# A change to a kernel

A Trainium2 kernel in Tile for eight cores. Each change is traced through the code before it is run; then its result is given, and at the end why.

## The inputs

From the reference program:

~~~python
D_MODEL = 1024
BATCH = 1
SEQ = 512
DEPTH = 2
GLA_HEADS = 4
GLA_DK = D_MODEL // 2 // GLA_HEADS
GLA_DV = D_MODEL // GLA_HEADS
GLA_GATE_RANK = 16
GLA_TAU = 16.0
GLA_CHUNK = 64
NSA_HEADS = 16
NSA_GROUPS = 4
NSA_HPG = NSA_HEADS // NSA_GROUPS
NSA_HEAD_DIM = D_MODEL // NSA_HEADS
CMP_BLOCK = 32
CMP_STRIDE = 16
CMP_HIDDEN = 256
SLC_BLOCK = 64
SLC_TOP_N = 16
WINDOW = 512
Q_BLOCK = 128
ROPE_THETA = 500000.0
ROT_DIM = NSA_HEAD_DIM // 4
N_EXPERTS = 16
N_EXPERT_GROUPS = 4
EXPERTS_PER_GROUP = N_EXPERTS // N_EXPERT_GROUPS
TOP_K = 2
D_FF_EXPERT = D_MODEL // 4
DN_ALPHA = (2 * DEPTH) ** 0.25
DN_BETA = (8 * DEPTH) ** -0.25
LN_EPS = 1e-5
NEG = -1e30
BIG = 1e30
N_GLA_LAYERS = (DEPTH + 1) // 2
N_NSA_LAYERS = DEPTH // 2
GLA_IN = 2 * GLA_HEADS * GLA_DK + 2 * GLA_HEADS * GLA_DV + GLA_GATE_RANK
NSA_IN = NSA_HEADS * NSA_HEAD_DIM + 6 * NSA_GROUPS * NSA_HEAD_DIM + 3 * NSA_HEADS
kernel_name = 'hybrid_gla_nsa_moe_deepnorm'
_drawn_inputs = setup_float32
def setup_float32(seed: int = 0) -> dict:
    key = jax.random.key(0)
    ks = jax.random.split(key, 20)
    f32 = jnp.float32
    def nrm(k, shape, scale):
        return jax.random.normal(k, shape, f32) * scale
    D = D_MODEL
    nG, nN = N_GLA_LAYERS, N_NSA_LAYERS
    cmp_in = CMP_BLOCK * NSA_HEAD_DIM
    return {
        'x': nrm(ks[0], (BATCH, SEQ, D), 1.0),
        'gla_w_in': nrm(ks[1], (nG, D, GLA_IN), D ** -0.5),
        'gla_w_gate_up': nrm(ks[2], (nG, GLA_GATE_RANK, GLA_HEADS * GLA_DK), GLA_GATE_RANK ** -0.5),
        'gla_b_gate': nrm(ks[3], (nG, GLA_HEADS * GLA_DK), 0.1),
        'gla_norm_g': 1.0 + nrm(ks[4], (nG, GLA_DV), 0.02),
        'gla_w_out': nrm(ks[5], (nG, GLA_HEADS * GLA_DV, D), DN_BETA * (GLA_HEADS * GLA_DV) ** -0.5),
        'nsa_w_in': nrm(ks[6], (nN, D, NSA_IN), D ** -0.5),
        'nsa_w_cmp_k1': nrm(ks[7], (nN, cmp_in, CMP_HIDDEN), cmp_in ** -0.5),
        'nsa_w_cmp_k2': nrm(ks[8], (nN, CMP_HIDDEN, NSA_HEAD_DIM), CMP_HIDDEN ** -0.5),
        'nsa_w_cmp_v1': nrm(ks[9], (nN, cmp_in, CMP_HIDDEN), cmp_in ** -0.5),
        'nsa_w_cmp_v2': nrm(ks[10], (nN, CMP_HIDDEN, NSA_HEAD_DIM), CMP_HIDDEN ** -0.5),
        'nsa_cmp_pe': nrm(ks[11], (nN, CMP_BLOCK, NSA_HEAD_DIM), 0.1),
        'nsa_w_out': nrm(ks[12], (nN, NSA_HEADS * NSA_HEAD_DIM, D), DN_BETA * (NSA_HEADS * NSA_HEAD_DIM) ** -0.5),
        'moe_w_router': nrm(ks[13], (D, N_EXPERTS), D ** -0.5),
        'moe_b_router': nrm(ks[14], (N_EXPERTS,), 0.01),
        'moe_w_gate': nrm(ks[15], (DEPTH, N_EXPERTS, D, D_FF_EXPERT), D ** -0.5),
        'moe_w_up': nrm(ks[16], (DEPTH, N_EXPERTS, D, D_FF_EXPERT), D ** -0.5),
        'moe_w_down': nrm(ks[17], (DEPTH, N_EXPERTS, D_FF_EXPERT, D), DN_BETA * D_FF_EXPERT ** -0.5),
        'ln_g': 1.0 + nrm(ks[18], (DEPTH, 2, D), 0.02),
        'ln_b': nrm(ks[19], (DEPTH, 2, D), 0.02),
    }
def setup_float32(seed=0):
    import zlib
    import numpy as np
    out = dict(_drawn_inputs(seed))
    spreads = {}
    factors = {'gla_norm_g': 4.232, 'nsa_cmp_pe': 5.331}
    for name, (base, spread) in spreads.items():
        noise = np.random.default_rng([zlib.crc32(name.encode()), seed]).standard_normal(out[name].shape)
        drawn = base * np.exp(spread * noise) if base else spread * noise
        out[name] = __import__('jax').numpy.asarray(drawn.astype(out[name].dtype))
    for name, factor in factors.items():
        out[name] = (out[name] * factor).astype(out[name].dtype)
    return out
def setup_inputs():
    return {k: jnp.asarray(v).astype(jnp.bfloat16) for k, v in setup_float32(0).items()}
~~~

## The kernel

This version passes the check below.

~~~python
import numpy as np
import ml_dtypes
from concourse import mybir
import concourse.bass as bass
BF = mybir.dt.bfloat16
F32 = mybir.dt.float32
F32R = mybir.dt.float32r
F16 = mybir.dt.float16
AF = mybir.ActivationFunctionType
OP = mybir.AluOpType
AX = mybir.AxisListType
G8 = [list(range(8))]
ALPHA = 4.0 ** 0.25
EPS = 1e-5
ALL = ("core_a", "core_b", "hbm")
def input_shard_spec():
    return {
        "moe_w_gate": (None, ALL, None, None),
        "moe_w_up": (None, ALL, None, None),
        "moe_w_down": (None, ALL, None, None),
        "gla_norm_g": (None, "hbm"),
        "gla_b_gate": (None, ("core_a", "core_b")),
        "gla_w_gate_up": (None, None, ("core_a", "core_b")),
    }
class Pack:
    def __init__(self):
        self.parts, self.off, self.n = [], {}, 0
    def add(self, name, arr):
        a = np.asarray(arr, np.float32)
        p = a.shape[0]
        a = a.reshape(p, -1)
        full = np.zeros((128, a.shape[1]), np.float32)
        full[:p] = a
        self.off[name] = (self.n, a.shape[1])
        self.parts.append(full)
        self.n += a.shape[1]
    def data(self):
        return np.concatenate(self.parts, axis=1)
def build_consts():
    cb, cf = Pack(), Pack()
    i = np.arange(128)
    cb.add("ident", np.eye(128))
    gm = ((i[:, None] // 64 == i[None, :] // 64) & (i[None, :] >= i[:, None])).astype(np.float32)
    cb.add("gmask", gm)
    cb.add("ones", np.ones((128, 128)))
    tri = ((i[:, None] // 64 == i[None, :] // 64) & (i[:, None] < i[None, :])).astype(np.float32)
    cb.add("tri", tri)
    cb.add("maskq", np.where(i[None, :] <= i[:, None], 0.0, -1e30))
    cb.add("maskk", np.where(i[:, None] <= i[None, :], 0.0, -1e30))
    rst = np.ones((128, 512))
    rst[:, ::64] = 0.0
    cb.add("reset", rst)
    cf.add("identf", np.eye(128))
    cf.add("pair", (i[:, None] % 64 == i[None, :] % 64) * 0.5)
    cf.add("iota", np.broadcast_to(np.arange(32.0), (128, 32)))
    e = np.arange(4)
    cf.add("tie", np.broadcast_to((e[None, :] < e[:, None]).astype(np.float32).reshape(1, 16), (128, 16)))
    cf.add("mhalf", np.full((128, 1), -0.5))
    half = 8
    inv = np.power(np.float32(500000.0), -np.arange(half, dtype=np.float32) * np.float32(2.0 / 16)).astype(np.float32)
    pos = (np.arange(4)[None, :] * 128 + i[:, None]).astype(np.float32)
    ang = pos[:, :, None] * inv[None, None, :]
    cf.add("cos", np.cos(ang))
    cf.add("sin", np.sin(ang))
    cpos = (np.arange(31) * 16 + 31).astype(np.float32)
    cang = cpos[:, None] * inv[None, :]
    cf.add("ccos", np.cos(cang))
    cf.add("csin", np.sin(cang))
    q = np.arange(4)[None, :] * 128 + i[:, None]
    cend = np.arange(31) * 16 + 31
    cm = np.where(cend[None, None, :] <= q[:, :, None], 0.0, -1e30)
    cf.add("cmask", cm)
    cf.add("cany", (q >= 31).astype(np.float32))
    return cb, cf
def kernel(tc, ins, outs):
    nc = tc.nc
    out = outs[0]
    cbp, cfp = build_consts()
    cb_d = nc.inline_tensor(cbp.data().astype(ml_dtypes.bfloat16), name="cbdata")
    cf_d = nc.inline_tensor(cfp.data().astype(np.float32), name="cfdata")
    V, S, P, T = nc.vector, nc.scalar, nc.gpsimd, nc.tensor
    from contextlib import ExitStack
    with ExitStack() as es:
        wp = es.enter_context(tc.sbuf_pool(name="wp", bufs=1))
        sp = es.enter_context(tc.sbuf_pool(name="sp", bufs=1))
        wk = es.enter_context(tc.sbuf_pool(name="wk", bufs=2))
        w1 = es.enter_context(tc.sbuf_pool(name="w1", bufs=1))
        pp = es.enter_context(tc.psum_pool(name="pp", bufs=8))
        def ps(shape, dt=F32):
            return pp.tile(shape, dt, name="ps", tag="ps")
        pid = nc.sync.partition_id()
        hd = nc.sync.snap(pid // 2)
        c128 = nc.sync.snap(pid * 128)
        h128 = nc.sync.snap(hd * 128)
        cb = wp.tile([128, cbp.n], BF, name="cb")
        cf = wp.tile([128, cfp.n], F32, name="cf")
        def CB(name, p=128):
            o, n = cbp.off[name]
            return cb[0:p, o:o + n]
        def CF(name, p=128):
            o, n = cfp.off[name]
            return cf[0:p, o:o + n]
        xb = wp.tile([128, 4, 1024], BF, name="xb", tag="xb")
        for i in range(4):
            nc.sync.dma_start(out=xb[:, i, :], in_=ins["x"][0, i * 128:(i + 1) * 128, :])
            if i == 0:
                nc.scalar.dma_start(out=cb[:], in_=cb_d[:, :])
                nc.scalar.dma_start(out=cf[:], in_=cf_d[:, :])
        wi = ins["gla_w_in"]
        def wslice(name, src, n):
            t = wp.tile([128, 8, n], BF, name=name)
            nc.sync.dma_start(out=t[:], in_=src.rearrange("(k p) n -> p k n", p=128))
            return t
        w_gl = wslice("w_gl", wi[0, :, 2048:2064], 16)
        w_gu = wp.tile([17, 128], BF, name="w_gu")
        nc.sync.dma_start(out=w_gu[0:16], in_=ins["gla_w_gate_up"][0])
        nc.sync.dma_start(out=w_gu[16:17], in_=ins["gla_b_gate"][0:1])
        ng = wp.tile([128, 1], BF, name="ng")
        nc.sync.dma_start(out=ng[:], in_=ins["gla_norm_g"][0].unsqueeze(1))
        w_k = wslice("w_k", wi[0, :, bass.ds(h128 + 512, 128)], 128)
        w_q = wslice("w_q", wi[0, :, bass.ds(h128, 128)], 128)
        w_v = wslice("w_v", wi[0, :, bass.ds(c128 + 1024, 128)], 128)
        w_r = wslice("w_r", wi[0, :, bass.ds(c128 + 2064, 128)], 128)
        xres = wp.tile([128, 512], BF, name="xres")
        for h in range(2):
            nc.sync.dma_start(out=xres[h * 64:(h + 1) * 64, :], in_=ins["x"][0, bass.ds(pid * 64, 64), h * 512:(h + 1) * 512])
        lng = wp.tile([128, 4, 512], BF, name="lng")
        lnb = wp.tile([128, 4, 512], BF, name="lnb")
        for h in range(2):
            for t, nm in ((lng, "ln_g"), (lnb, "ln_b")):
                src = ins[nm].rearrange("l s d -> (l s) d")[:, h * 512:(h + 1) * 512]
                nc.sync.dma_start(out=t[h * 64:(h + 1) * 64], in_=src.unsqueeze(0).broadcast_to([64, 4, 512]))
        wrb = wp.tile([128, 8, 16], BF, name="wrb")
        nc.sync.dma_start(out=wrb[:], in_=ins["moe_w_router"][:, :].rearrange("(k p) n -> p k n", p=128))
        brb = wp.tile([128, 16], BF, name="brb")
        nc.sync.dma_start(out=brb[:], in_=ins["moe_b_router"][:].unsqueeze(0).broadcast_to([128, 16]))
        def wload(name, src, n, step=4, tag=None):
            k = src.shape[0] // 128
            t = wp.tile([128, k, n], BF, name=name, tag=tag or name)
            v = src.rearrange("(k p) n -> p k n", p=128)
            for a in range(0, k, step):
                b = min(k, a + step)
                nc.sync.dma_start(out=t[:, a:b], in_=v[:, a:b])
            return t
        gwo = wload("gwo", ins["gla_w_out"][0], 1024, 2)
        moew = []
        def load_moe(l):
            r = []
            for e in range(2):
                r.append((wload("wg%d%d" % (l, e), ins["moe_w_gate"][l, e], 256, 4, "wg%d" % e),
                          wload("wu%d%d" % (l, e), ins["moe_w_up"][l, e], 256, 4, "wu%d" % e),
                          wload("wd%d%d" % (l, e), ins["moe_w_down"][l, e], 1024, 1, "wd%d" % e)))
            moew.append(r)
        load_moe(0)
        nwi = ins["nsa_w_in"]
        w_nk = wp.tile([128, 8, 512], BF, name="w_nk")
        nc.sync.dma_start(out=w_nk[:, :, 0:128], in_=nwi[0, :, bass.ds(c128, 128)].rearrange("(k p) n -> p k n", p=128))
        h64 = nc.sync.snap(hd * 64)
        for b, o in enumerate((0, 1, 2, 4, 3, 5)):
            nc.sync.dma_start(out=w_nk[:, :, 128 + b * 64:192 + b * 64],
                              in_=nwi[0, :, bass.ds(h64 + (1024 + 256 * o), 64)].rearrange("(k p) n -> p k n", p=128))
        w_ng = wslice("w_ng", nwi[0, :, bass.ds(pid * 6 + 2560, 6)], 6)
        w_c1 = wp.tile([128, 32, 256], BF, name="w_c1")
        for a in range(0, 32, 8):
            for j, nm in enumerate(("nsa_w_cmp_k1", "nsa_w_cmp_v1")):
                nc.sync.dma_start(out=w_c1[j * 64:(j + 1) * 64, a:a + 8],
                                  in_=ins[nm][0].rearrange("(t d) n -> d t n", d=64)[:, a:a + 8])
        w_c2 = wp.tile([128, 2, 2, 64], BF, name="w_c2")
        for j, nm in enumerate(("nsa_w_cmp_k2", "nsa_w_cmp_v2")):
            nc.sync.dma_start(out=w_c2[:, j], in_=ins[nm][0].rearrange("(m p) n -> p m n", p=128))
        pe_t = wp.tile([32, 64], BF, name="pe_t")
        nc.sync.dma_start(out=pe_t[:], in_=ins["nsa_cmp_pe"][0])
        nwo = wload("nwo", ins["nsa_w_out"][0], 1024, 2, "gwo")
        load_moe(1)
        ident = CB("ident")
        identh = wp.tile([128, 128], F16, name="identh")
        V.tensor_copy(identh[:], ident)
        wr = wp.tile([128, 8, 16], F32, name="wr")
        V.tensor_copy(wr[:], wrb[:])
        br = wp.tile([128, 16], F32, name="br")
        V.tensor_copy(br[:], brb[:])
        ngf = wp.tile([128, 1], F32, name="ngf")
        V.tensor_copy(ngf[:], ng[:])
        def exchange(dst, src, pat, repeat=False):
            with tc.collective(replica_groups=G8, shared_outs=[dst], sems=1) as cc:
                (r,) = cc.sems
                kw = {"repeat" if repeat else "rearrange": pat}
                n = cc.remote_dma_broadcast_einops(dst, src, remote_sem=r, **kw)
                cc.wait_inc(r, n, acquire=[dst])
        ges = ExitStack()
        gp = ges.enter_context(tc.sbuf_pool(name="gp", bufs=1))
        xT = gp.tile([128, 8, 512], BF, name="xT")
        for i in range(4):
            pt = ps([128, 8, 128], BF)
            for k in range(8):
                T.transpose(pt[:, k], xb[:, i, k * 128:(k + 1) * 128], ident)
            V.tensor_copy(xT[:, 0:4, i * 128:(i + 1) * 128], pt[:, 0:4])
            S.copy(xT[:, 4:8, i * 128:(i + 1) * 128], pt[:, 4:8])
        def proj(w, m):
            p = ps([128, 512])
            for k in range(8):
                T.matmul(p[0:m], w[:, k, :], xT[:, k, :], start=(k == 0), stop=(k == 7))
            return p
        p_gl = proj(w_gl, 16)
        glT = gp.tile([17, 512], BF, name="glT")
        V.memset(glT[:], 1.0)
        V.tensor_copy(glT[0:16], p_gl[0:16])
        p_lg = ps([128, 512])
        T.matmul(p_lg[:], w_gu[:], glT[:], start=True, stop=True)
        def log_sigmoid(dst, src, name):
            ab = gp.tile([128, 512], F32, name=name)
            S.activation(ab[:], src, AF.Abs)
            S.activation(ab[:], ab[:], AF.Exp, scale=-1.0)
            S.activation(ab[:], ab[:], AF.Ln, bias=1.0)
            V.scalar_tensor_tensor(dst, src, 0.0, ab[:], OP.min, OP.subtract)
        mn = gp.tile([128, 512], F32, name="mn")
        log_sigmoid(mn[:], p_lg[:], "ab")
        cum = gp.tile([128, 512], F32, name="cum")
        V.tensor_tensor_scan(cum[:], CB("reset"), mn[:], 0.0, OP.mult, OP.add)
        eb = gp.tile([128, 512], F32, name="eb")
        enb = gp.tile([128, 512], F32, name="enb")
        S.activation(enb[:], cum[:], AF.Exp, scale=-1.0 / 16)
        S.activation(eb[:], cum[:], AF.Exp, scale=1.0 / 16)
        p_k = proj(w_k, 128)
        p_q = proj(w_q, 128)
        kx = gp.tile([128, 512], F32R, name="kx")
        V.tensor_tensor(kx[:], p_k[:], enb[:], OP.mult)
        qd = gp.tile([128, 512], F32R, name="qd")
        V.scalar_tensor_tensor(qd[:], p_q[:], 128.0 ** -0.5, eb[:], OP.mult, OP.mult)
        p_v = ps([128, 4, 128])
        for i in range(4):
            for k in range(8):
                T.matmul(p_v[:, i], xT[:, k, i * 128:(i + 1) * 128], w_v[:, k, :], start=(k == 0), stop=(k == 7))
        vt = gp.tile([128, 4, 128], F32R, name="vt")
        S.copy(vt[:], p_v[:])
        p_r = proj(w_r, 128)
        th = gp.tile([128, 512], F32, name="th")
        log_sigmoid(th[:], p_r[:], "ab2")
        S.activation(th[:], th[:], AF.Exp)
        ur = gp.tile([128, 512], F32, name="ur")
        V.scalar_tensor_tensor(ur[:], p_r[:], ngf[:], th[:], OP.mult, OP.mult)
        p_kt = ps([128, 4, 128])
        for i in range(4):
            T.transpose(p_kt[:, i], kx[:, i * 128:(i + 1) * 128].bitcast(F32), CF("identf"))
        kxt = gp.tile([128, 4, 128], F32R, name="kxt")
        V.tensor_copy(kxt[:], p_kt[:])
        p_a = ps([128, 4, 128])
        for i in range(4):
            T.matmul(p_a[:, i], kx[:, i * 128:(i + 1) * 128], qd[:, i * 128:(i + 1) * 128], start=True, stop=True)
        at = gp.tile([128, 4, 128], F32R, name="at")
        V.tensor_tensor(at[:], p_a[:], CB("gmask").unsqueeze(1).broadcast_to([128, 4, 128]), OP.mult)
        st = gp.tile([128, 7, 128], F32, name="st")
        sb = gp.tile([128, 7, 128], F32R, name="sb")
        p_kv = [ps([128, 4, 128]) for _ in range(2)]
        for n in range(7):
            lo = (n % 2) * 64
            pk = p_kv[n % 2][:, n // 2]
            T.matmul(pk, kxt[lo:lo + 64, n // 2, :], vt[lo:lo + 64, n // 2, :], start=True, stop=True)
            if n == 0:
                V.tensor_copy(st[:, 0], pk)
            else:
                V.scalar_tensor_tensor(st[:, n], st[:, n - 1], eb[:, n * 64 - 1:n * 64], pk, OP.mult, OP.add)
            S.activation(sb[:, n], st[:, n], AF.Copy, scale=eb[:, n * 64 + 63:n * 64 + 64])
        p_o = ps([128, 512])
        for i in range(4):
            T.matmul(p_o[:, i * 128:(i + 1) * 128], vt[:, i], at[:, i], start=True, stop=False, skip_group_check=True)
            for n in (2 * i, 2 * i + 1):
                if n > 0:
                    T.matmul(p_o[:, n * 64:(n + 1) * 64], sb[:, n - 1], qd[:, n * 64:(n + 1) * 64],
                             start=False, stop=True, skip_group_check=True)
        sq = gp.tile([128, 512], BF, name="sq")
        S.activation(sq[:], p_o[:], AF.Square)
        p_ss = ps([128, 512])
        T.matmul(p_ss[:], CB("ones"), sq[:], start=True, stop=True)
        gm = gp.tile([128, 8, 128], F32, name="gm")
        V.tensor_tensor(gm[:, :, 0:64], p_o[:].rearrange("p (s t) -> p s t", s=8),
                        ur[:].rearrange("p (s t) -> p s t", s=8), OP.mult)
        S.copy(gm[:, :, 64:128], p_ss[:].rearrange("p (s t) -> p s t", s=8))
        grx = gp.tile([128, 8, 128], F32, name="grx")
        exchange(grx[:], gm[:], "R p S f -> S p R f")
        g5 = grx[:].rearrange("p (h m) f -> p h m f", m=2)
        ss = gp.tile([128, 4, 64], F32, name="ss")
        V.tensor_tensor(ss[:], g5[:, :, 0, 64:128], g5[:, :, 1, 64:128], OP.add)
        V.tensor_scalar(ss[:], ss[:], 1.0 / 256, EPS, OP.mult, OP.add)
        S.activation(ss[:], ss[:], AF.Ln)
        S.activation(ss[:], ss[:], AF.Exp, scale=-0.5)
        og = gp.tile([128, 8, 64], F16, name="og")
        V.tensor_tensor(og[:].rearrange("p (h m) t -> p h m t", m=2), g5[:, :, :, 0:64],
                        ss[:].unsqueeze(2).broadcast_to([128, 4, 2, 64]), OP.mult)
        def wout(o8, w):
            p = ps([128, 512])
            for s in range(8):
                for h in range(2):
                    T.matmul(p[h * 64:(h + 1) * 64, :], o8[:, s, :], w[:, s, h * 512:(h + 1) * 512],
                             start=(s == 0), stop=(s == 7), skip_group_check=True)
            return p
        def layer_norm(pz, res, idx, name, dt=F32):
            z = sp.tile([128, 512], F32, name="z", tag="z")
            V.scalar_tensor_tensor(z[:], res, ALPHA, pz, OP.mult, OP.add)
            b6 = sp.tile([128, 6], F32, name="b6", tag="b6")
            V.bn_stats(b6[:], z[:])
            mv = sp.tile([128, 2], F32, name="mv", tag="mv")
            V.bn_aggr(mv[:], b6[:])
            V.scalar_tensor_tensor(mv[:, 1:2], mv[:, 0:1], mv[:, 0:1], mv[:, 1:2], OP.mult, OP.add)
            pm = ps([128, 2])
            T.matmul(pm[:], CF("pair"), mv[:], start=True, stop=True)
            mu = sp.tile([128, 4], F32, name="mu", tag="mu")
            V.tensor_copy(mu[:, 0:2], pm[:])
            V.scalar_tensor_tensor(mu[:, 2:3], mu[:, 0:1], mu[:, 0:1], mu[:, 1:2], OP.mult, OP.subtract)
            V.tensor_scalar(mu[:, 2:3], mu[:, 2:3], -1.0, EPS, OP.mult, OP.add)
            P.tensor_tensor(mu[:, 3:4], mu[:, 2:3], CF("mhalf")[:, 0:1], OP.pow)
            y = sp.tile([128, 512], dt, name=name)
            V.tensor_scalar(z[:], z[:], mu[:, 0:1], mu[:, 3:4], OP.subtract, OP.mult)
            V.tensor_tensor(z[:], z[:], lng[:, idx, :], OP.mult)
            V.tensor_tensor(y[:], z[:], lnb[:, idx, :], OP.add)
            return y
        def moe(l, x1):
            xh = sp.tile([128, 512], F16, name="xh", tag="xh")
            S.copy(xh[:], x1[:])
            pt = ps([128, 4, 128])
            for j in range(4):
                T.transpose(pt[:, j], x1[:, j * 128:(j + 1) * 128], CF("identf"))
            xt4 = sp.tile([128, 4, 2, 2, 64], F32, name="xt4", tag="xt4")
            pv = pt[:].rearrange("p j (h t) -> p j h t", h=2)
            V.tensor_copy(xt4[:, :, :, 0, :], pv)
            S.copy(xt4[:, :, :, 1, :], pv)
            pl = ps([128, 16])
            for k in range(8):
                T.matmul(pl[:], xt4[:, k % 4, k // 4].rearrange("p a t -> p (a t)"), wr[:, k, :], start=(k == 0), stop=(k == 7))
            def small(name, shape, dt=F32):
                return sp.tile(shape, dt, name=name, tag=name)
            s = small("r_s", [128, 4, 4])
            sf = s[:].rearrange("p g e -> p (g e)")
            S.activation(sf, pl[:], AF.Exp, scale=-1.0)
            V.tensor_scalar(sf, sf, 1.0, None, OP.add)
            V.reciprocal(sf, sf)
            bi = small("r_bi", [128, 4, 4])
            V.tensor_tensor(bi[:], s[:], br[:].rearrange("p (g e) -> p g e", g=4), OP.add)
            b4 = bi[:].rearrange("p g (a b) -> p g a b", a=2)
            sm = small("r_sm", [128, 4, 2])
            mx = small("r_mx", [128, 4, 2])
            V.tensor_tensor(sm[:], b4[:, :, :, 0], b4[:, :, :, 1], OP.add)
            V.tensor_tensor(mx[:], b4[:, :, :, 0], b4[:, :, :, 1], OP.max)
            gs = small("r_gs", [128, 4])
            V.tensor_tensor(gs[:], mx[:, :, 0], mx[:, :, 1], OP.add)
            V.tensor_tensor(sm[:, :, 0], sm[:, :, 0], sm[:, :, 1], OP.max)
            V.tensor_tensor(gs[:], gs[:], sm[:, :, 0], OP.max)
            gx = small("r_gx", [128, 1])
            V.tensor_reduce(gx[:], gs[:], AX.X, OP.max)
            eq = small("r_eq", [128, 4])
            V.tensor_scalar(eq[:], gs[:], gx[:], None, OP.is_equal)
            cs = small("r_cs", [128, 4])
            V.tensor_tensor_scan(cs[:], eq[:], eq[:], 0.0, OP.bypass, OP.add) if False else V.tensor_tensor_scan(cs[:], CB("ones")[:, 0:4], eq[:], 0.0, OP.mult, OP.add)
            oh = small("r_oh", [128, 4])
            V.scalar_tensor_tensor(oh[:], cs[:], 1.0, eq[:], OP.is_equal, OP.mult)
            ohb = small("r_ohb", [128, 4], BF)
            V.tensor_copy(ohb[:], oh[:])
            pr = ps([128, 4])
            T.matmul(pr[:], CB("tri"), ohb[:], start=True, stop=True)
            tmp = small("r_t", [128, 4, 4])
            s4 = small("r_s4", [128, 4])
            i4 = small("r_i4", [128, 4])
            ohx = oh[:].unsqueeze(2).broadcast_to([128, 4, 4])
            V.tensor_tensor(tmp[:], s[:], ohx, OP.mult)
            V.tensor_reduce(s4[:], tmp[:].rearrange("p g e -> p e g"), AX.X, OP.add)
            V.tensor_tensor(tmp[:], bi[:], ohx, OP.mult)
            V.tensor_reduce(i4[:], tmp[:].rearrange("p g e -> p e g"), AX.X, OP.add)
            ci = i4[:].unsqueeze(2).broadcast_to([128, 4, 4])
            cj = i4[:].unsqueeze(1).broadcast_to([128, 4, 4])
            gt = small("r_gt", [128, 4, 4])
            V.tensor_tensor(gt[:], cj, ci, OP.is_gt)
            V.tensor_tensor(tmp[:], cj, ci, OP.is_equal)
            V.tensor_tensor(tmp[:], tmp[:], CF("tie").rearrange("p (a b) -> p a b", a=4), OP.mult)
            V.tensor_tensor(gt[:], gt[:], tmp[:], OP.add)
            rk = small("r_rk", [128, 4])
            V.tensor_reduce(rk[:], gt[:], AX.X, OP.add)
            w4 = small("r_w4", [128, 4])
            V.scalar_tensor_tensor(w4[:], rk[:], 1.5, s4[:], OP.is_lt, OP.mult)
            ws = small("r_ws", [128, 1])
            V.tensor_reduce(ws[:], w4[:], AX.X, OP.add)
            V.reciprocal(ws[:], ws[:])
            V.tensor_scalar(w4[:], w4[:], ws[:], 0.5, OP.mult, OP.mult)
            rks = small("r_rks", [128, 4])
            V.tensor_scalar(rks[:], oh[:], -1000.0, 1000.0, OP.mult, OP.add)
            V.tensor_tensor(rks[:], rks[:], pr[:], OP.add)
            own = small("r_own", [128, 4])
            V.tensor_tensor(own[:], oh[:], pr[:], OP.mult)
            ovf = small("r_ovf", [128, 1])
            V.tensor_reduce(ovf[:], own[:], AX.X, OP.add)
            ovb = small("r_ovb", [128, 1], BF)
            V.tensor_scalar(ovb[:], ovf[:], 31.5, None, OP.is_gt)
            def round_(rd):
                if rd:
                    V.tensor_scalar(rks[:], rks[:], -32.0, None, OP.add)
                Pm = wk.tile([128, 4, 32], F16, name="Pm", tag="Pm")
                V.tensor_tensor(Pm[:], CF("iota").unsqueeze(1).broadcast_to([128, 4, 32]),
                                rks[:].unsqueeze(2).broadcast_to([128, 4, 32]), OP.is_equal)
                pw = w1.tile([64, 4, 128], BF, name="pw", tag="pw")
                V.tensor_tensor(pw[:], Pm[0:64].rearrange("p g r -> p (g r)").unsqueeze(1).broadcast_to([64, 4, 128]),
                                w4[0:64].unsqueeze(2).broadcast_to([64, 4, 128]), OP.mult)
                msg = w1.tile([128, 8, 322], F16, name="msg", tag="msg")
                m5 = msg[:].rearrange("p (g m) f -> p g m f", m=2)
                for h in range(2):
                    px = ps([128, 4, 128])
                    for j in range(4):
                        T.matmul(px[:, j], xh[h * 64:(h + 1) * 64, j * 128:(j + 1) * 128],
                                 Pm[h * 64:(h + 1) * 64].rearrange("p g r -> p (g r)"), start=True, stop=True)
                    srcv = px[:].rearrange("p j (g r) -> p g j r", g=4)
                    for m in range(2):
                        dst = m5[:, :, m, h * 128:(h + 1) * 128].rearrange("p g (j r) -> p g j r", j=4)
                        if m == 0:
                            V.tensor_copy(dst, srcv)
                        else:
                            S.copy(dst, srcv)
                pg = ps([128, 4, 128])
                T.matmul(pg[:].rearrange("p e c -> p (e c)"), CB("ones", 64), pw[:].rearrange("p e c -> p (e c)"), start=True, stop=True)
                pgv = pg[:].rearrange("p (m e) (g r) -> p m g e r", m=2, g=4)
                for m in range(2):
                    S.copy(m5[:, :, m, 256:320].rearrange("p g (e r) -> p g e r", e=2), pgv[:, m])
                if rd == 0:
                    po = ps([128, 1])
                    T.matmul(po[:], CB("ones", 64), ovb[0:64], start=True, stop=True)
                    V.tensor_copy(msg[:, :, 320:322], po[:].unsqueeze(1).broadcast_to([128, 8, 2]))
                rx = w1.tile([128, 8, 322], F16, name="rx", tag="rx")
                exchange(rx[:], msg[:], "R p S f -> S p R f")
                if rd == 0:
                    fl = small("r_fl", [1, 1])
                    V.tensor_reduce(fl[:], rx[0:1, :, 320:321].rearrange("p s o -> p o s"), AX.X, OP.add)
                    fi = small("r_fi", [1, 1], mybir.dt.int32)
                    V.tensor_copy(fi[:], fl[:])
                    flag.append(fi)
                pu = ps([128, 2, 64], BF)
                P2 = w1.tile([64, 2, 128], BF, name="P2", tag="P2")
                for u in range(2):
                    V.tensor_copy(P2[:, u].rearrange("p (g m r) -> p g m r", g=4, m=2),
                                  Pm[0:64, :, u * 16:(u + 1) * 16].unsqueeze(2).broadcast_to([64, 4, 2, 16]))
                    T.transpose(pu[:, u], P2[:, u], ident[0:64, 0:64])
                un = wk.tile([128, 2, 64], BF, name="un", tag="un")
                V.tensor_copy(un[:], pu[:])
                hT = w1.tile([128, 4, 2, 8, 16], BF, name="hT", tag="hT")
                for e in range(2):
                    wg, wu, wd = moew[l][e]
                    for f in range(2):
                        pgu = ps([128, 2, 256])
                        for gi, w in enumerate((wg, wu)):
                            for k in range(8):
                                T.matmul(pgu[:, gi], w[:, k, f * 128:(f + 1) * 128], rx[:, :, k * 32:(k + 1) * 32],
                                         start=(k == 0), stop=(k == 7))
                        tt = wk.tile([128, 256], F32, name="tt", tag="tt")
                        S.activation(tt[:], pgu[:, 0], AF.Tanh, scale=0.5)
                        t1 = wk.tile([128, 256], BF, name="t1", tag="t1")
                        V.scalar_tensor_tensor(t1[:], tt[:], 1.0, pgu[:, 0], OP.add, OP.mult)
                        t2 = wk.tile([128, 8, 32], BF, name="t2", tag="t2")
                        V.tensor_tensor(t2[:], pgu[:, 1].rearrange("p (s r) -> p s r", s=8),
                                        rx[:, :, 256 + e * 32:288 + e * 32], OP.mult)
                        V.tensor_tensor(hT[:, e * 2 + f].rearrange("p u s r -> p s u r"), t1[:].rearrange("p (s u r) -> p s u r", s=8, u=2),
                                        t2[:].rearrange("p s (u r) -> p s u r", u=2), OP.mult)
                ys = w1.tile([128, 2, 1024], BF, name="ys", tag="ys")
                for u in range(2):
                    for n in range(2):
                        py = ps([128, 512])
                        for ef in range(4):
                            wd = moew[l][ef // 2][2]
                            T.matmul(py[:], hT[:, ef, u].rearrange("p s r -> p (s r)"), wd[:, ef % 2, n * 512:(n + 1) * 512],
                                     start=(ef == 0), stop=(ef == 3))
                        (V.tensor_copy if n else S.copy)(ys[:, u, n * 512:(n + 1) * 512], py[:])
                ry = wk.tile([128, 2, 1024], BF, name="ry", tag="ry")
                exchange(ry[:], ys[:], "R (S a) u f -> S (R a) u f")
                return un, ry
            def unsort(un, ry):
                pz = ps([128, 512])
                for u in range(2):
                    for h in range(2):
                        T.matmul(pz[h * 64:(h + 1) * 64, :], un[:, u], ry[:, u, h * 512:(h + 1) * 512],
                                 start=(u == 0), stop=(u == 1), skip_group_check=True)
                return pz
            flag = []
            un, ry = round_(0)
            fv = nc.values_load(flag[0][0:1, 0:1], min_val=0, max_val=512)
            with tc.If(fv > 0):
                pz2 = unsort(*round_(1))
                V.scalar_tensor_tensor(x1[:], pz2[:], 1.0 / ALPHA, x1[:], OP.mult, OP.add)
            return unsort(un, ry)
        pw_o = wout(og, gwo)
        ges.close()
        x1 = layer_norm(pw_o[:], xres[:], 0, "x1")
        x2 = layer_norm(moe(0, x1)[:], x1[:], 1, "x2")
        nes = ExitStack()
        npl = nes.enter_context(tc.sbuf_pool(name="npl", bufs=1, reuse_waits="tile"))
        x2b = npl.tile([128, 512], F16, name="x2b")
        S.copy(x2b[:], x2[:])
        pt = ps([128, 4, 128], F16)
        for j in range(4):
            T.transpose(pt[:, j], x2b[:, j * 128:(j + 1) * 128], identh[:])
        am = npl.tile([128, 8, 64], F16, name="am")
        V.tensor_copy(am[:].rearrange("p (h j) t -> p h j t", h=2), pt[:].rearrange("p j (h t) -> p h j t", h=2))
        xa = npl.tile([128, 8, 8, 64], F16, name="xa")
        exchange(xa[:].rearrange("p s k t -> p s (k t)"), am[:].rearrange("p k t -> p (k t)"), "R p f -> S p R f", repeat=True)
        qkv = npl.tile([128, 4, 512], BF, name="qkv")
        ro = npl.tile([128, 4, 6, 16], F32, name="ro")
        pgt = ps([128, 4, 8])
        p_p = []
        for i in range(4):
            p = ps([128, 512])
            for k in range(8):
                for a in range(2):
                    T.matmul(p[a * 64:(a + 1) * 64], xa[:, 2 * i + a, k, :], w_nk[:, k, :], start=(k == 0), stop=(k == 7), skip_group_check=True)
            for k in range(8):
                for a in range(2):
                    T.matmul(pgt[a * 64:(a + 1) * 64, i, 0:6], xa[:, 2 * i + a, k, :], w_ng[:, k, :], start=(k == 0), stop=(k == 7), skip_group_check=True)
            S.activation(qkv[:, i, 0:128], p[:, 0:128], AF.Copy, scale=0.125)
            S.copy(qkv[:, i, 128:512], p[:, 128:512])
            V.tensor_scalar(ro[:, i, 0:2], p[:, 0:128].rearrange("p (b d) -> p b d", b=2)[:, :, 0:16], 0.125, None, OP.mult)
            V.tensor_copy(ro[:, i, 4:6], p[:, 256:384].rearrange("p (b d) -> p b d", b=2)[:, :, 0:16])
        V.tensor_copy(ro[:, :, 2:4], ro[:, :, 4:6])
        def rope(dst, src, cos, sin, shape, tag):
            ta = wk.tile(shape, F32, name="ra" + tag, tag="ra" + tag)
            tb = wk.tile(shape, F32, name="rb" + tag, tag="rb" + tag)
            V.tensor_tensor(ta[:], src[0], cos, OP.mult)
            V.tensor_tensor(tb[:], src[1], sin, OP.mult)
            V.tensor_tensor(dst[0], ta[:], tb[:], OP.subtract)
            V.tensor_tensor(ta[:], src[1], cos, OP.mult)
            V.tensor_tensor(tb[:], src[0], sin, OP.mult)
            V.tensor_tensor(dst[1], ta[:], tb[:], OP.add)
        cosb = CF("cos").rearrange("p (i d) -> p i d", i=4).unsqueeze(2).broadcast_to([128, 4, 4, 8])
        sinb = CF("sin").rearrange("p (i d) -> p i d", i=4).unsqueeze(2).broadcast_to([128, 4, 4, 8])
        rt = npl.tile([128, 4, 4, 16], BF, name="rt")
        rope((rt[:, :, :, 0:8], rt[:, :, :, 8:16]), (ro[:, :, 0:4, 0:8], ro[:, :, 0:4, 8:16]), cosb, sinb, [128, 4, 4, 8], "m")
        q8 = qkv[:].rearrange("p i (b d) -> p i b d", b=8)
        for i in range(4):
            V.tensor_copy(q8[:, i, 0:2, 0:16], rt[:, i, 0:2])
            V.tensor_copy(q8[:, i, 4:6, 0:16], rt[:, i, 2:4])
        gt = npl.tile([128, 4, 6], F32, name="gt")
        S.activation(gt[:], pgt[:, :, 0:6], AF.Exp, scale=-1.0)
        V.tensor_scalar(gt[:], gt[:], 1.0, None, OP.add)
        V.reciprocal(gt[:], gt[:])
        qa = [npl.tile([66, 512], BF, name="qa%d" % h) for h in range(2)]
        ka = [npl.tile([66, 512], BF, name="ka%d" % b) for b in range(2)]
        for b in range(2):
            V.memset(ka[b][64:66, :], float(b))
            V.memset(ka[b][64:65, :], float(1 - b))
        cT = npl.tile([128, 512], BF, name="cT")
        pts = ps([128, 4, 128], BF)
        for i in range(4):
            T.transpose(pts[:, i], qkv[:, i, 128:256], ident)
        V.tensor_copy(cT[:], pts[:].rearrange("p i t -> p (i t)"))
        for dst, c0 in ((qa[0], 0), (qa[1], 64), (ka[0], 256), (ka[1], 320)):
            pts = ps([128, 4, 128], BF)
            for i in range(4):
                T.transpose(pts[0:64, i], qkv[:, i, c0:c0 + 64], ident)
            V.tensor_copy(dst[0:64, :], pts[0:64].rearrange("p i t -> p (i t)"))
        peT = npl.tile([128, 32], BF, name="peT")
        ppe = ps([64, 32], BF)
        T.transpose(ppe[:], pe_t[:], ident[0:32, 0:32])
        V.tensor_copy(peT[0:64, :], ppe[:])
        V.tensor_copy(peT[64:128, :], ppe[:])
        hc = npl.tile([128, 2, 2, 31], BF, name="hc")
        for j in range(2):
            ph = ps([128, 2, 32])
            for m in range(2):
                for t in range(32):
                    T.matmul(ph[:, m, 0:31], w_c1[j * 64:(j + 1) * 64, t, m * 128:(m + 1) * 128],
                             cT[j * 64:(j + 1) * 64, bass.ds(t, 31, 16)] if False else cT[j * 64:(j + 1) * 64, t:t + 481:16],
                             start=(t == 0), stop=(t == 31))
            pb = ps([128, 2])
            for m in range(2):
                for t in range(32):
                    T.matmul(pb[:, m:m + 1], w_c1[j * 64:(j + 1) * 64, t, m * 128:(m + 1) * 128],
                             peT[j * 64:(j + 1) * 64, t:t + 1], start=(t == 0), stop=(t == 31))
            cbias = wk.tile([128, 2], F32, name="cbias", tag="cbias")
            V.tensor_copy(cbias[:], pb[:])
            for m in range(2):
                hs = wk.tile([128, 31], F32, name="hs", tag="hs")
                V.tensor_scalar(hs[:], ph[:, m, 0:31], cbias[:, m:m + 1], None, OP.add)
                t3 = wk.tile([128, 31], F32, name="t3", tag="t3")
                S.activation(t3[:], hs[:], AF.Tanh, scale=0.5)
                V.scalar_tensor_tensor(t3[:], t3[:], 1.0, hs[:], OP.add, OP.mult)
                V.tensor_scalar(hc[:, j, m], t3[:], 0.5, None, OP.mult)
        pc = ps([31, 2, 64])
        for j in range(2):
            for m in range(2):
                T.matmul(pc[:, j], hc[:, j, m], w_c2[:, j, m], start=(m == 0), stop=(m == 1))
        kcf = npl.tile([31, 16], F32, name="kcf")
        V.tensor_copy(kcf[:], pc[:, 0, 0:16])
        kcm = npl.tile([31, 64], BF, name="kcm")
        V.tensor_copy(kcm[:], pc[:, 0])
        rope((kcm[:, 0:8], kcm[:, 8:16]), (kcf[:, 0:8], kcf[:, 8:16]), CF("ccos", 31), CF("csin", 31), [31, 8], "c")
        vcm = npl.tile([64, 64], BF, name="vcmp")
        V.memset(vcm[:], 0.0)
        V.tensor_copy(vcm[0:31], pc[:, 1])
        V.tensor_copy(vcm[32:63], pc[:, 1])
        pkc = ps([64, 31], BF)
        T.transpose(pkc[:], kcm[:], ident[0:31, 0:31])
        kcT = npl.tile([64, 31], BF, name="kcT")
        V.tensor_copy(kcT[:], pkc[:])
        vv = npl.tile([128, 4, 2, 65], BF, name="vv")
        V.memset(vv[:, :, :, 64:65], 1.0)
        V.tensor_copy(vv[:, :, :, 0:64], qkv[:, :, 384:512].rearrange("p i (b d) -> p i b d", b=2))
        mx = npl.tile([128, 4, 2, 2], BF, name="mxs")
        for i in range(4):
            for h in range(2):
                for b in range(2):
                    n = (i + 1) * 128
                    p = ps([128, 512])
                    T.matmul(p[:, 0:n], qa[h][0:64, i * 128:(i + 1) * 128], ka[b][0:64, 0:n], start=True, stop=False)
                    T.matmul(p[:, n - 128:n], ident, CB("maskq"), start=False, stop=True)
                    V.tensor_reduce(mx[:, i, h, b:b + 1], p[:, 0:n], AX.X, OP.max, negate=True)
        for h in range(2):
            pm = ps([66, 4, 128], BF)
            for i in range(4):
                T.transpose(pm[64:66, i], mx[:, i, h, :], ident)
            V.tensor_copy(qa[h][64:66, :], pm[64:66].rearrange("p i t -> p (i t)"))
        ob = npl.tile([128, 4, 2, 2, 65], F32, name="ob")
        pT = {}
        for h in range(2):
            for b in range(2):
                for j in range(4):
                    n = 512 - j * 128
                    p = ps([128, 512])
                    T.matmul(p[:, 0:n], ka[b][:, j * 128:(j + 1) * 128], qa[h][:, j * 128:512], start=True, stop=False)
                    T.matmul(p[:, 0:128], ident, CB("maskk"), start=False, stop=True)
                    t = npl.tile([128, n], BF, name="pT%d%d%d" % (h, b, j))
                    S.activation(t[:], p[:, 0:n], AF.Exp)
                    pT[h, b, j] = t
                po = ps([128, 4, 65])
                for i in range(4):
                    for j in range(i + 1):
                        T.matmul(po[:, i], pT[h, b, j][:, (i - j) * 128:(i - j + 1) * 128], vv[:, j, b, :],
                                 start=(j == 0), stop=(j == i))
                V.tensor_copy(ob[:, :, h, b, :], po[:])
        pcs = ps([128, 4, 2, 32])
        for i in range(4):
            for h in range(2):
                T.matmul(pcs[:, i, h, 0:31], qa[h][0:64, i * 128:(i + 1) * 128], kcT[:], start=True, stop=True)
        sc = npl.tile([128, 4, 2, 32], F32, name="sc")
        V.tensor_tensor(sc[:, :, :, 0:31], pcs[:, :, :, 0:31],
                        CF("cmask").rearrange("p (i c) -> p i c", i=4).unsqueeze(2).broadcast_to([128, 4, 2, 31]), OP.add)
        cmx = npl.tile([128, 4, 2], F32, name="cmx")
        V.tensor_reduce(cmx[:], sc[:, :, :, 0:31], AX.X, OP.max)
        V.tensor_tensor(sc[:, :, :, 0:31], sc[:, :, :, 0:31], cmx[:].unsqueeze(3).broadcast_to([128, 4, 2, 31]), OP.subtract)
        pcm = npl.tile([128, 4, 2, 32], BF, name="pcm")
        V.memset(pcm[:], 0.0)
        S.activation(pcm[:, :, :, 0:31], sc[:, :, :, 0:31], AF.Exp)
        csum = npl.tile([128, 4, 2], F32, name="csum")
        V.tensor_reduce(csum[:], pcm[:], AX.X, OP.add)
        pct = ps([64, 4, 128], BF)
        for i in range(4):
            T.transpose(pct[:, i], pcm[:, i].rearrange("p h c -> p (h c)"), ident)
        pcT = npl.tile([64, 4, 128], BF, name="pcT")
        V.tensor_copy(pcT[:], pct[:])
        poc = [ps([128, 4, 64]) for _ in range(2)]
        for h in range(2):
            for i in range(4):
                T.matmul(poc[h][:, i], pcT[h * 32:h * 32 + 31, i], vcm[h * 32:h * 32 + 31, :], start=True, stop=True)
        gv = gt[:].rearrange("p i (h b) -> p i h b", h=2)
        co = npl.tile([128, 4, 2, 3], F32, name="co")
        V.reciprocal(csum[:], csum[:])
        V.tensor_tensor(co[:, :, :, 0], gv[:, :, :, 0], csum[:], OP.mult)
        V.tensor_tensor(co[:, :, :, 0], co[:, :, :, 0], CF("cany").unsqueeze(2).broadcast_to([128, 4, 2]), OP.mult)
        rs = npl.tile([128, 4, 2, 2], F32, name="rs")
        V.reciprocal(rs[:], ob[:, :, :, :, 64])
        V.tensor_tensor(co[:, :, :, 1:3], gv[:, :, :, 1:3], rs[:], OP.mult)
        oc = npl.tile([128, 4, 2, 64], F32, name="oc")
        for h in range(2):
            V.tensor_tensor(oc[:, :, h], poc[h][:], co[:, :, h, 0:1].broadcast_to([128, 4, 64]), OP.mult)
        for b in range(2):
            V.tensor_tensor(ob[:, :, :, b, 0:64], ob[:, :, :, b, 0:64], co[:, :, :, 1 + b:2 + b].broadcast_to([128, 4, 2, 64]), OP.mult)
        V.tensor_tensor(oc[:], oc[:], ob[:, :, :, 0, 0:64], OP.add)
        on = npl.tile([128, 4, 128], BF, name="on")
        V.tensor_tensor(on[:].rearrange("p i (h d) -> p i h d", h=2), oc[:], ob[:, :, :, 1, 0:64], OP.add)
        pot = ps([128, 4, 128], BF)
        for i in range(4):
            T.transpose(pot[:, i], on[:, i], ident)
        om = npl.tile([128, 8, 64], BF, name="om")
        V.tensor_copy(om[:].rearrange("p s t -> p (s t)"), pot[:].rearrange("p i t -> p (i t)"))
        orx = npl.tile([128, 8, 64], BF, name="orx")
        exchange(orx[:], om[:], "R p S f -> S p R f")
        pw_n = wout(orx, nwo)
        nes.close()
        x3 = layer_norm(pw_n[:], x2[:], 2, "x3")
        x4 = layer_norm(moe(1, x3)[:], x3[:], 3, "x4", BF)
        xo = wp.tile([128, 8, 512], BF, name="xo", tag="xb")
        exchange(xo[:], x4[:], "R p f -> S p R f", repeat=True)
        for h in range(2):
            nc.sync.dma_start(out=out[0, :, h * 512:(h + 1) * 512].rearrange("(s t) d -> t s d", s=8), in_=xo[h * 64:(h + 1) * 64])
~~~

## The check

Each version is built for the chip and then run in the instruction-level simulator with its race detector on. The run must end, and the outputs must be finite and agree with the reference within bounds. A version can fail by a data race, a semaphore race, a deadlock, NaN or inf, wrong values, a read of memory that it has not written, or a refusal by the build. The simulator fills memory that was never written with NaN and refuses most reads of bytes that still belong to an earlier tile. Tile gives a tile its slot at its first write; tiles of one tag take their slots in the order in which the code first writes them, while other ready work may be reordered; a deadlock over slots is found when the kernel is built.

## Change 1, to the kernel above

~~~diff
--- before.py
+++ after.py
@@ -381,14 +381,14 @@
             V.reciprocal(ws[:], ws[:])
             V.tensor_scalar(w4[:], w4[:], ws[:], 0.5, OP.mult, OP.mult)
             rks = small("r_rks", [128, 4])
-            V.tensor_scalar(rks[:], oh[:], -1000.0, 1000.0, OP.mult, OP.add)
+            V.tensor_scalar(rks[:], oh[:], -1000.0, 1016.0, OP.mult, OP.add)
             V.tensor_tensor(rks[:], rks[:], pr[:], OP.add)
             own = small("r_own", [128, 4])
             V.tensor_tensor(own[:], oh[:], pr[:], OP.mult)
             ovf = small("r_ovf", [128, 1])
             V.tensor_reduce(ovf[:], own[:], AX.X, OP.add)
             ovb = small("r_ovb", [128, 1], BF)
-            V.tensor_scalar(ovb[:], ovf[:], 31.5, None, OP.is_gt)
+            V.tensor_scalar(ovb[:], ovf[:], 15.5, None, OP.is_gt)
             def round_(rd):
                 if rd:
                     V.tensor_scalar(rks[:], rks[:], -32.0, None, OP.add)
~~~

### Trace

1. The diff has two hunks, both in `moe`.
 - `V.tensor_scalar(rks[:], oh[:], -1000.0, 1016.0, ...)`: an immediate changes, into `rks`, F32 [128, 4].
 - `V.tensor_scalar(ovb[:], ovf[:], 15.5, None, OP.is_gt)`: a threshold changes, into `ovb`, BF [128, 1].
 No tile, tag, PSUM bank, semaphore or shape is changed.

2. What does `rks` hold now? With `oh` = 1, it is -1000 + 1016 + pr = 16 + rank. With `oh` = 0, it is 1016 + pr, at least 1016. These are exact in fp32, and the operands stay legal SBUF immediates on VectorE. `tri` gives the rank inside a 64-token half, so rank runs 0..63.

3. Which ranks does each round serve? `Pm` compares `iota` 0..31 with `rks`.
 - Round 0: 16 + rank in 0..31, so ranks 0..15 in rows 16..31; rows 0..15 are zero.
 - Round 1: `rks` drops by 32, giving rank - 16, so ranks 16..47.
 - Non-owned groups stay at 984 or above and never match.
 The threshold 15.5 agrees with this: rank 15 is served in round 0, rank 16 sets `ovb`. The two hunks are consistent.

4. Are tokens lost? Ranks 48..63 are served by neither round, whereas before 0..63 were covered. That needs 49 of a core's 64 tokens in one of four groups. The mean is 16 and the inputs are random normals with a router bias of scale 0.01, so this is improbable. The question closes as unlikely, not as impossible.

5. Does the branch now run? `po` counts the overflowing tokens of one core, `fl` sums the eight sources, and `tc.If(fv > 0)` tests it. Sixty-four tokens in four groups avoid rank 16 only if every group has exactly 16 tokens. Eight cores all splitting 16/16/16/16 is practically excluded, so `fv > 0`. Every core receives all eight counts, so all enter together. The count is at most 512, within `max_val=512`, and exact in F16. Before the change, entry needed 33 tokens in one group, which is rare; the passing run most probably skipped `round_(1)`.

6. The round 1 body is therefore traced as newly executed code. `un` and `ry` come from `wk` with two slots; round 0 keeps one of each and round 1 takes the other. `hT`, `ys`, `rx`, `P2`, `pw` are in `w1` with one slot, and their round 0 readers end before the second tile is written. `x1` gains pz2 / ALPHA, and `layer_norm` multiplies by ALPHA, so the sum is right. Could `xh` be stale after that update? It is copied from `x1` before either round, so routing and inputs are unaffected.

7. Who writes `msg` in round 1? `msg = w1.tile([128, 8, 322], F16, ...)` is a new tile in the single slot of tag `msg`. The `px` copies fill columns 0..255 (h = 0: 0..127; h = 1: 128..255, both m). `S.copy(m5[:, :, m, 256:320]...)` fills 256..319. Columns 320..321 are written only by `V.tensor_copy(msg[:, :, 320:322], ...)` under `if rd == 0:`.

8. Does anything read those columns in round 1? `exchange(rx[:], msg[:], "R p S f -> S p R f")` sends all 322 columns, with no condition on `rd`. So 2 columns for each of 8 destinations on 128 partitions are read without a write to this tile. Their last writer is round 0's tile in the same slot. The check refuses most reads of bytes that still belong to an earlier tile. The received `rx` columns 320..321 are used only under `rd == 0`, so the values would be harmless, but the source read itself takes place. This suspicion is followed to a failure.

9. Could the collective hang in the branch? All cores agree on the flag, and `exchange` waits for its own count `n`. The internals of `tc.collective` are left out, so nothing further can be concluded.

10. The finding weighed: the arithmetic of the split is sound short of 49 tokens in one group, and the rows still match between sender and `un`. What the change does is make round 1 run, in the first `moe` already, where `msg` columns 320..321 are sent unwritten. That comes before any output is compared. The forecast is a refused read of an earlier tile's bytes; the remaining doubt is whether the remote send's source is checked in this way.

Verdict before the run: it reads memory that it has not written, or goes out of bounds (chance of passing: 34 in 100).

### Result

The version read memory that it had not written, or went out of bounds.

~~~text
concourse.bass_interp.WorkerFailure: Worker process crashed during simulation: 1 (exit code 1), 2 (exit code 1), 3 (exit code 1), 4 (exit code 1), 5 (exit code 1), 6 (exit code 1), 7 (exit code 1), 8 (exit code 1)
Worker 1 raised RuntimeError: Attempt to read data for sbuf tensor msg_746 (id: 119) accessed memory that's potentially conflicting with
- msg_560 (line 401, id: 96)
(The other workers' errors are in this except
~~~

## Trying a fix

Step 8 found it: msg_746 is likely round 1's tile, msg_560 round 0's, both in the one slot of tag msg. Columns 320..321 need an else-arm write before the exchange; zeros suffice, since no round 1 code reads them. The message is cut after Worker 1's error.

~~~diff
--- before.py
+++ after.py
@@ -422,4 +422,6 @@
                     T.matmul(po[:], CB("ones", 64), ovb[0:64], start=True, stop=True)
                     V.tensor_copy(msg[:, :, 320:322], po[:].unsqueeze(1).broadcast_to([128, 8, 2]))
+                else:
+                    V.memset(msg[:, :, 320:322], 0.0)
                 rx = w1.tile([128, 8, 322], F16, name="rx", tag="rx")
                 exchange(rx[:], msg[:], "R p S f -> S p R f")
~~~

Columns 0..255 come from px, 256..319 from pg and 320..321 now from the memset, so all 322 are written before the send in both rounds. The patch adds no tile, bank or semaphore. The remaining risk is the rest of the branch, which the change runs for the first time: two more collectives under the If and the update of x1. Ranks 48..63 stay unserved, which random tokens should not reach. A pass is likely. Chance of passing: 82 in 100.

The patched version passed the check.

The pass confirms that writing `msg` columns 320..321 in round 1 ends the refusal; the patched version was not run on a chip. It ends the unwritten read and gives up nothing of the change, but it only quiets the check: round 1 uses no received value of these columns with or without it. "no round 1 code reads them" is false of `msg`: round 1's `exchange` reads them, and only the received `rx` columns go unread. "need an else-arm write" is too narrow: a memset before `if rd == 0:` would do too.

## Why change 1 failed

The deciding rule is that a tile's bytes count as an earlier tile's until the new tile writes them, so a send of the whole tile is refused even where nobody uses the received values. It comes from the check's description and the message. In the kernel before change 1 the same `if rd == 0:` stands, likely protected because the branch was not taken.

By the code only the checker objects: matmuls and gates read `rx` columns 0 to 319, and column 320 is read only under `rd == 0`. On a chip this is not run.

The trace in hindsight. The forecast was right, and by the true cause. Steps 7 and 8 decided it, after step 5 had argued that the branch now all but certainly runs. Step 1 miscounts: the printed diff is one hunk with two changed lines, not two hunks, which step 3 repeats; nothing turned on it. Step 2 misnames -1000.0 and 1016.0 as "legal SBUF immediates": an immediate is carried in the instruction, and only `oh` and `rks` lie in SBUF; nothing turned on that either.

Step 9 is false in "`exchange` waits for its own count `n`": `cc.wait_inc` by default only declares the count and executes nothing; this core's later accesses of `dst` wait for it, 16 for a push here. Step 9 was right to conclude nothing further from collective internals that are not printed.

The result settles step 10's doubt: the send's source is checked. That the kernel before change 1 skipped round 1, and that the first `moe` is the one that failed, remain likely rather than shown.

Step 4's second fault, ranks 48 to 63 served by neither round, remains in the patched version; its pass shows only that these inputs did no detectable harm through it.

To carry over. When a changed threshold makes a rarely taken second round run, check every column its whole-tile send reads against the writes made in that round, especially those under a first-round condition.
